# A change to a kernel

A Trainium2 kernel in raw Bass. Each change is traced through the code before it is run; then its result is given, and at the end why.

## The inputs

From the reference program:

~~~python
D_MODEL = 1024
BATCH = 1
SEQ = 1024
DEPTH = 1
DEC_BATCH = 1
DEC_SEQ = 64
PAST_LEN = 256
CHUNK = 64
N_META = 16
D_CONV = D_MODEL // 2
CONV_WIDTH = 3
RET_HEADS = 4
RET_HEAD_DIM = 128
D_RET = RET_HEADS * RET_HEAD_DIM
D_MIX = D_CONV + D_RET
D_FF = 4 * D_MODEL
ROPE_BASE = 10000.0
NORM_EPS = 1e-6
GN_EPS = 1e-5
D_IN = 3 * D_CONV + 4 * D_RET
IN_SPLITS = (D_CONV, 2 * D_CONV, 3 * D_CONV, 3 * D_CONV + D_RET, 3 * D_CONV + 2 * D_RET, 3 * D_CONV + 3 * D_RET)
kernel_name = "hymba_shortconv_retnet_stream_step"
_drawn_inputs = setup_inputs
def setup_inputs(seed: int = 0) -> dict:
    key = jax.random.key(seed)
    ks = jax.random.split(key, 14)
    f32 = jnp.float32
    return {
        "x_prompt": jax.random.normal(ks[0], (BATCH, SEQ, D_MODEL), f32),
        "x_sample": jax.random.normal(ks[1], (DEC_BATCH, DEC_SEQ, D_MODEL), f32),
        "state_conv": jax.random.normal(ks[2], (DEPTH, DEC_BATCH, CONV_WIDTH - 1, D_CONV), f32),
        "state_ret": 0.5 * jax.random.normal(ks[3], (DEPTH, DEC_BATCH, RET_HEADS, RET_HEAD_DIM, RET_HEAD_DIM), f32),
        "meta_tokens": jax.random.normal(ks[4], (N_META, D_MODEL), f32),
        "norm_mix_w": 1.0 + 0.02 * jax.random.normal(ks[5], (DEPTH, D_MODEL), f32),
        "w_in": jax.random.normal(ks[6], (DEPTH, D_MODEL, D_IN), f32) * D_MODEL ** -0.5,
        "conv_w": jax.random.normal(ks[7], (DEPTH, CONV_WIDTH, D_CONV), f32) * CONV_WIDTH ** -0.5,
        "ret_gn_w": 1.0 + 0.02 * jax.random.normal(ks[8], (DEPTH, D_RET), f32),
        "w_out": jax.random.normal(ks[9], (DEPTH, D_MIX, D_MODEL), f32) * D_MIX ** -0.5,
        "norm_ffn_w": 1.0 + 0.02 * jax.random.normal(ks[10], (DEPTH, D_MODEL), f32),
        "w_up": jax.random.normal(ks[11], (DEPTH, D_MODEL, D_FF), f32) * D_MODEL ** -0.5,
        "w_down": jax.random.normal(ks[12], (DEPTH, D_FF, D_MODEL), f32) * D_FF ** -0.5,
        "norm_final_w": 1.0 + 0.02 * jax.random.normal(ks[13], (D_MODEL,), f32),
    }
def setup_inputs(seed=0):
    import zlib
    import numpy as np
    out = dict(_drawn_inputs(seed))
    spreads = {}
    factors = {'ret_gn_w': 21.857, 'norm_ffn_w': 10.561, 'norm_final_w': 20.413, 'state_conv': 5.04}
    for name, (base, spread) in spreads.items():
        noise = np.random.default_rng([zlib.crc32(name.encode()), seed]).standard_normal(out[name].shape)
        drawn = base * np.exp(spread * noise) if base else spread * noise
        out[name] = __import__('jax').numpy.asarray(drawn.astype(out[name].dtype))
    for name, factor in factors.items():
        out[name] = (out[name] * factor).astype(out[name].dtype)
    return out
~~~

## The kernel

This version passes the check below. Parts that the changes do not touch are left out, as marked.

~~~python
from contextlib import ExitStack
import numpy as np
import concourse.bass as bass
from concourse import mybir
F32 = mybir.dt.float32
F32R = mybir.dt.float32r
ALU = mybir.AluOpType
ACT = mybir.ActivationFunctionType
P = 128
D = 1024
SEQ = 1024
SAMPLE = 64
# ... lines 13 to 16 left out
HD = 128
# ... lines 18 to 21 left out
KT = D // P
TX = META + SEQ + SAMPLE
# ... lines 24 to 27 left out
XTILES = (TX + P - 1) // P
META_AT = [META - 2, META - 1, *range(META - 2)]
SB = 384
# ... lines 31 to 41 left out
IN_BANK = {"D0": D0_BANK, "D1": D1_BANK, "P1": C21_BANK, "P6": C21_BANK, "P7": C21_BANK, "P4": C21_BANK, "P2": C11_BANK,
           "P5": C12_BANK, "P3": C12_BANK}
IN_OPENS = ["P1", "P2", "P5"]
IN_TAPS = ["P1", "P6", "P5"]
IN_SUMS = ["C11", "C22", "C12"]
I_RAW = ["A11", "A12", "A21", "A22"]
I_SUM = ["S3", "S1", "S2", "S4"]
I_HI = ["A11", "A12", "A21", "A22", "S3", "S1", "S2", "S4"]
I_LO = ["A11", "A12", "A21", "A22", "S2", "S1", "S3", "S4"]
EV_DVE = ["k.D0", "k.C11", "q.D1", "q.C22", "q.C21", "k.C12", "c.D0", "c.C11", "c.C12", "b.C21", "b.C22", "b.D1"]
EV_ACT = ["g.D0", "g.C11", "xt.D1", "xt.C22", "g.C12", "xt.C21"]
# ... lines 53 to 59 stand in the diff
BY_ACT = ["kC", "kA", "kB"]
BY_DVE = [s for s in STEPS if s not in BY_ACT]
KORDER = [0, 1, 2, 4, 5, 6, 7, 3]
# ... lines 63 to 68 left out
OPS = 7
P1, P2, P6, P5, P7, P4, P3 = range(OPS)
# ... lines 71 to 78 left out
W_RAW = {"A11": (0, 0), "A12": (0, 1), "A21": (1, 0), "A22": (1, 1)}
# ... lines 80 to 100 left out
H_OF = {P1: (0, 0), P2: (0, 0), P6: (0, 1), P3: (0, 1), P4: (1, 0), P5: (1, 1), P7: (1, 1)}
# ... lines 102 to 113 left out
def constants():
    half = HD // 2
# ... lines 116 to 134 left out
def build(nc, x_prompt, x_sample, state_conv, state_ret, meta_tokens, norm_mix_w, w_in, conv_w, ret_gn_w,
# ... lines 136 to 138 left out
    with ctx:
# ... lines 140 to 145 left out
        def sb(name, shape, at, dt=F32):
            return nc.alloc_sbuf_tensor_at(name, shape, dt, offset=at)
        xt_dram = nc.dram_tensor("xt_parts", [4, P, 4, SB], F32, kind="Internal").ap()
        tx_dram = nc.dram_tensor("tx_parts", [4, P, 4, SB], F32, kind="Internal").ap()
        r1 = region(36864 + 28672 + 2 * SLOTS * 2048)
        hn_hi = sb("hn_hi", [P, KT, TX], r1, F32R)
        hn_lo = sb("hn_lo", [P, KT, TX], r1 + 36864, F32R)
# ... lines 153 to 155 left out
        r_ih = r1 + 36864 + KT * TX * 4
# ... lines 157 to 180 left out
        y_more = sb("y_more", [P, 2, D], r_fl + 5 * 2048)
        y_first = [sb("y_first0", [P, D], r_do + P5 * 2048), sb("y_first1", [P, D], r_do + OPS * 2048 + P5 * 2048)]
        assert P7 == P5 + 1
        i_hi = {name: sb(f"i_hi_{name}", [P, 512], r_ih + 2048 * n, F32R) for n, name in enumerate(I_HI)}
        i_low = {name: r_il + 2048 * n for n, name in enumerate(["A11", "A12", "A21", "A22", "S3", "S4"])}
# ... lines 186 to 190 left out
        xr = sb("xr", [P, 4, D], r_mid + HEADS * TY * 4)
        wv_hi = sb("wv_hi", [P, KT, 512], r2, F32R)
# ... lines 193 to 198 stand in the diff
        mid = sb("mid", [P, KT, TY], r_mid)
        mid_hi = sb("mid_hi", [P, KT, TP], r2, F32R)
# ... lines 201 to 212 left out
        cw = sb("cw", [P, 3], region(12))
        hist = sb("hist", [P, 2], region(8))
# ... lines 215 to 220 stand in the diff
        r3 = place["at"]
        u = sb("u", [P, TX + 2], region((TX + 2) * 4))
        junk = sb("junk", [P, D], r3)
        cos_t = sb("cos_t", [P, TX], region(TX * 4))
        sin_t = sb("sin_t", [P, TX], region(TX * 4))
        qT = sb("qT", [P, SEQ + P], region((SEQ + P) * 4))
        kT = sb("kT", [P, SEQ + P], region((SEQ + P) * 4))
# ... lines 228 to 242 left out
        i_lo["A11"] = i_hi["S2"]
        i_lo["A12"] = i_hi["S4"]
# ... lines 245 to 251 stand in the diff
        pp = [ctx.enter_context(nc.psum_tensor(f"pp{n}", [P, 1024], F32)) for n in range(4)]
        ps = [pp[n // 2][:, n % 2 * 512:n % 2 * 512 + 512] for n in range(8)]
        def T1(t):
            return (1, 4) if t == 2 else [(2, 5), (6, 7)][t % 2]
        RET = [6, 7]
        def sem(name):
            return ctx.enter_context(nc.semaphore(name))
        eps_ready = sem("eps_ready")
# ... lines 260 to 265 stand in the diff
        v_done = sem("v_done")
        v_taken = sem("v_taken")
# ... lines 268 to 270 left out
        rope_in = sem("rope_in")
# ... lines 272 to 275 left out
        xt_done = sem("xt_done")
        hn_hi_ready = sem("hn_hi_ready")
        hn_ready = sem("hn_ready")
# ... lines 279 to 287 left out
        in_sum = sem("in_sum")
        ev_dve = sem("ev_dve")
# ... lines 290 to 296 stand in the diff
        ret_done = sem("ret_done")
        ret_act = sem("ret_act")
# ... lines 299 to 413 left out
        def tx_part(name, low):
            if name in tx_hi:
                return (tx_lo if low else tx_hi)[name][:, :, :]
            half, col = {"B11": (0, 0), "B21": (1, 0), "T1": (0, SB), "B22": (1, SB)}[name]
# ... lines 418 to 440 left out
        def h_part(p, q):
            second, nh = H_OF[p]
# ... lines 443 to 455 left out
        def x_part(name, k, low):
            if name in XT:
                return (xt_lo if low else xt_hi)[:, XT[name], k, :]
            half, col = {"B11": (0, 0), "B21": (1, 0), "T1": (0, SB), "B22": (1, SB)}[name]
# ... lines 460 to 466 left out
        LOW, HIGH = slice(0, 512), slice(512, 1024)
# ... lines 468 to 472 left out
        def _(sp):
            def load_x(t):
                if t >= 4:
                    sp.wait_ge(xt_done, 2 * (t - 3))
                for src, at, n in x_rows(X_ORDER[t]):
                    sp.dma_start(xr[at:at + n, t % 4, :], src).then_inc(x_in[t % 4], 16)
            def load_in(i, r, name, more=0):
                off = i * P + (UNITS[2 * r + (name[1] == "2")][1] + more)
                half = 4 * (name[2] == "2")
                sp.dma_start(i_raw[name][:, :].rearrange("p (k c) -> p k c", k=4),
                             w_in_t[:, half:half + 4, bass.ds(off, P)]).then_inc(iw_in[name], 16)
# ... lines 484 to 498 left out
                sp.wait_ge(ret_dve, 1 + i * len(BY_DVE) + n_dve("UC"))
                sp.dma_start(new_ret_sample[0, 0, bass.ds(i, 1), :, :].rearrange("a p c -> p (a c)"), s_new[:, :]).then_inc(s_new_out, 16)
# ... lines 501 to 508 stand in the diff
            for k in range(3, KT):
                load_wv(k)
            load_x(2)
            load_x(3)
            for name in ("A11", "A12", "A21", "A22"):
# ... lines 514 to 528 stand in the diff
            load_tx("T1")
            sp.wait_ge(v_done, XTILES)
            load_tx("T2")
            load_tx("T3")
            load_tx("T4")
            def load_out(m):
                k, nh = KORDER[m // 2], m % 2
                sp.dma_start(raw[m % 4], w_out_t[:, k, nh * 512:nh * 512 + 512]).then_inc(raw_in[m % 4], 16)
            def run(i, r):
                sp.wait_ge(in_sum, summed(i, r, "C11"))
                load_next(i, r, "A11")
                sp.wait_ge(iw_sum, n_part(I_SUM, i, r, "S4"))
                load_next(i, r, "A12")
                sp.wait_ge(blk_done, blk(i, r, "D1"))
# ... lines 543 to 546 left out
                sp.wait_ge(blk_done, blk(i, r, "P4"))
# ... lines 548 to 571 left out
            sp.dma_start(normw[:, :], norm_ffn_w[0:1, :].broadcast_to([P, D])).then_inc(normw_in, 16)
# ... lines 573 to 581 left out
            def load_w(g, name, at):
                a, half = W_RAW[name]
                sp.dma_start(fo_raw[:, at, :].rearrange("p (k c) -> p k c", k=4),
                             w_up_t[:, 4 * half:4 * half + 4, bass.ds((g * 2 + a) * P, P)]).then_inc(ww_in[name], 16)
# ... lines 586 to 607 left out
            def next_loads(g, last):
# ... lines 609 to 612 left out
                sp.wait_ge(prod_done, NPROD * g + n_prod(P2, 3))
                load_w(g + 1, "A22", W_AT["A22"])
                sp.wait_ge(f_sum_pool, 4 * g + F_SUMS.index("S4") + 1)
# ... lines 616 to 622 left out
                else:
                    sp.wait_ge(prod_done, NPROD * g + n_prod(P7, 3))
# ... lines 625 to 632 left out
            sp.dma_start(normw[:, :], norm_final_w.rearrange("(a n) -> a n", a=1).broadcast_to([P, D])).then_inc(normw_in, 16)
            def store(p, sl):
                t = FIN[p]
                dst = y_prompt[0, t * P:(t + 1) * P, :] if t < SEQ // P else y_sample[0]
                sp.dma_start(dst[:, sl], y_buf(p, rows(t), sl)).then_inc(y_out[p % 4], 16)
# ... lines 638 to 649 left out
        def _(act):
            def w_high(i, r, name):
# ... lines 652 to 658 left out
                act.activation(i_hi[name][:, :], i_raw[name][:, :], ACT.Copy).then_inc(iw_hi, 1)
# ... lines 660 to 662 left out
            def tx_high(name):
                act.wait_ge(tx_in[name], 16)
                act.activation(tx_part(name, False), tx_raw_part(name), ACT.Copy).then_inc(tx_hi_ready, 1)
            def root(t):
# ... lines 667 to 672 left out
                act.activation(small[0:n, t % 4, 1:2], small[0:n, t % 4, 0:1], ACT.Sqrt, scale=1.0 / D,
                               bias=eps[0:n, :]).then_inc(sd_ready, 1)
            def hi_half(t, b):
                n = xrows(t)
                act.wait_ge(xt_done, 2 * t + b + 1)
                at = X_ORDER[t] * P
# ... lines 679 to 687 stand in the diff
            def take_v(t):
                n = xrows(t)
                act.wait_ge(v_done, t + 1)
                if t == XTILES - 1:
                    act.wait_ge(pad_ready, 1)
                dst = v8[0:n, :, :] if t == XTILES - 1 else mid[0:n, 0:HEADS, X_ORDER[t] * P:X_ORDER[t] * P + P]
                act.activation(dst, ps[t % 2 * 3][0:n, :].rearrange("p (a c) -> p a c", a=HEADS),
                               ACT.Copy).then_inc(v_taken, 1)
# ... lines 696 to 700 left out
            hi_half(0, 0)
            root(1)
            hi_half(0, 1)
            for k in range(3, KT):
# ... lines 705 to 710 stand in the diff
            hi_parts(3)
            root(4)
            take_v(1)
            for t in range(2, XTILES):
                if t + 2 < XTILES:
                    hi_parts(t + 2)
                if t + 3 < XTILES:
                    root(t + 3)
# ... lines 719 to 724 stand in the diff
                if name == "P1":
                    act.wait_ge(iw_sum, n_part(I_SUM, i, r, "S3"))
                act.activation(i_taps[name][:, 0:SB], ps[IN_BANK[name]][:, 0:SB], ACT.Copy).then_inc(in_tap, 1)
            def evict(i, uname, what):
                un = [x[0] for x in UNITS].index(uname)
                n_bank, col, n = place_of(un, what)
                if what in IN_SUMS:
                    act.wait_ge(in_sum, summed(i, 1, what))
                else:
                    act.wait_ge(blk_done, blk(i, 1, "P4" if what == "C21" else what))
                bank = ps[n_bank]
                if uname == "g":
                    act.activation(vm(i + 4, col, n), bank[:, 0:n], ACT.Silu).then_inc(ev_act, 1)
                elif what != "D1":
                    if what == "C22":
                        act.wait_ge(ev_dve, NX + i * NX)
                    act.activation(u[:, META + col:META + col + n], bank[:, 0:n], ACT.Copy).then_inc(ev_act, 1)
                else:
                    act.wait_ge(ev_dve, NX + i * NX)
                    m = SEQ - col
                    act.activation(u[:, META + col:META + SEQ], bank[:, 0:m], ACT.Copy)
                    act.activation(u[:, META + SEQ + 2:TX + 2], bank[:, m:m + SAMPLE], ACT.Copy)
                    act.activation(u[:, META - 2:META], bank[:, m + SAMPLE:n], ACT.Copy).then_inc(ev_act, 1)
            def take_step(i, name):
# ... lines 749 to 760 left out
                elif name in ("oC", "oA", "oB"):
                    w, n = (1, SAMPLE) if name == "oC" else (4, P)
                    act.wait_ge(var_ready, i * 3 + ["oC", "oA", "oB"].index(name) + 1)
                    act.activation(small[0:n, 1, 0:w], small[0:n, 0, 0:w], ACT.Sqrt).then_inc(gsd_ready, 1)
            def tap0(i, j):
                a, w, off = [(0, SB, META - 2), (SB, SB, META - 2 + SB), (DIRECT, DW, META - 2 + DIRECT)][j]
                if j == 0:
                    act.wait_ge(ev_dve, evd(i, "c.C11"))
                    act.wait_ge(ret_done, i * NS + n_step("oB"))
                    act.wait_ge(head_in, 16 * 5 * (i + 1))
                    act.activation(u[:, META + SEQ:META + SEQ + 2], hist[:, :], ACT.Copy).then_inc(act_step, 1)
# ... lines 772 to 778 left out
            def split_out(m):
                act.wait_ge(raw_in[m % 4], 16 * (m // 4 + 1))
                if m == 0:
                    act.wait_ge(blk_done, blk(HEADS - 1, 2, "P5"))
                if m == 8:
                    act.wait_ge(blk_done, blk(HEADS - 1, 2, "P3"))
                act.activation(wo_hi[:, m // 2, m % 2 * 512:m % 2 * 512 + 512], raw[m % 4], ACT.Copy).then_inc(wo_hi_ready, 1)
            def mid_high(n):
                k = KORDER[n]
                if k < 3:
                    act.wait_ge(blk_done, blk(HEADS - 1, 2, "P6" if k < 2 else "P7"))
                elif k == 3:
                    act.wait_ge(ev_dve, evd(HEADS - 1, "b.D1"))
                elif k == 7:
                    act.wait_ge(ret_dve, 1 + len(BY_DVE) * HEADS)
                elif k > 4:
                    act.wait_ge(blk_done, blk(HEADS - 1, 2, "P4"))
                act.activation(mid_hi[:, k, 0:TY], mid[:, k, :], ACT.Copy).then_inc(mix_hi_ready, 1)
            def run(i, r, first, last):
                more = not (last and r + 1 == RUNS)
                def steps(place):
                    for name in AFTER.get((r, place), []):
                        take_step(i, name)
# ... lines 802 to 809 stand in the diff
                w_high(i, r, "S1")
                if first and r == 0:
                    tx_high("T2")
                take_tap(i, r, "P1")
                w_high(i, r, "S2")
                steps("P1")
                w_high(i, r, "S4")
                if r == 1:
                    evict(i, "g", "C11")
                steps("P2")
                if first and r == 0:
                    tx_high("T3")
# ... lines 822 to 826 left out
                steps("D1")
# ... lines 828 to 830 left out
                if first and r == 0:
                    tx_high("T4")
                take_tap(i, r, "P5")
                if r == 2:
                    tap0(i, 0)
                    if last:
                        split_out(0)
                        split_out(1)
                        mid_high(0)
# ... lines 840 to 845 stand in the diff
                    steps("P6")
                    steps("P5")
                    evict(i, "xt", "C22")
                    steps("P7")
                    evict(i, "g", "C12")
                    evict(i, "xt", "C21")
                    steps("P4")
            def iteration(i, first, last):
                for r in range(RUNS):
                    run(i, r, first, last)
            iteration(0, True, False)
# ... lines 857 to 863 stand in the diff
            def ht_hi(p):
                t = OUT_TILES[p]
                n = rows(t)
                act.wait_ge(ht_done, p + 1)
                for b in range(2):
                    act.activation(mid_hi[:, 4 * b:4 * b + 4, t * P:t * P + n],
                                   ps[HT_PAIRS[p % 2][b]][:, 0:4 * n].rearrange("p (k c) -> p k c", k=4),
                                   ACT.Copy).then_inc(ht_hi_ready, 1)
            def rms(p):
# ... lines 873 to 881 left out
                act.activation(fin[0:n, t, 2:3], fin[0:n, t, 0:1], ACT.Identity, scale=1.0 / D, bias=eps[0:n, :]).then_inc(ms2_ready, 1)
                act.wait_ge(ms2_ready, 3 * p + 3)
                act.activation(fin[0:n, t, 3:4], fin[0:n, t, 1:2], ACT.Sqrt, scale=1.0 / D, bias=fin[0:n, t, 2:3]).then_inc(sd2_ready, 1)
            def w_hi_part(g, name, first=False):
# ... lines 886 to 890 left out
                act.activation(fo_hi[:, at, :], fo_raw[:, at, :], ACT.Copy).then_inc(ww_hi, 1)
# ... lines 892 to 904 left out
            def d_hi(g, name):
# ... lines 906 to 910 left out
                act.activation(do_hi[:, i, :], do_raw[:, i, :], ACT.Copy).then_inc(d_hi_ready, 1)
            def f_hi(g, name, parts):
# ... lines 913 to 916 left out
                if name in SMALL:
                    i = SMALL.index(name)
                    act.activation(sf_hi(i), sf_raw(i), ACT.Copy).then_inc(f_hi_ready, 1)
                else:
                    act.activation(fo_hi[:, A_AT[name], :], fo_raw[:, A_AT[name], :], ACT.Copy).then_inc(f_hi_ready, 1)
# ... lines 922 to 939 left out
            def f_direct(g, a):
                act.wait_ge(up_done, NUP * g + n_up(["D0", "D1"][a]))
# ... lines 942 to 945 left out
            def f_c21(g):
                act.wait_ge(up_done, NUP * g + n_up("P4"))
# ... lines 948 to 955 left out
            def tap_copy(g, name):
# ... lines 957 to 959 left out
                act.activation(tap(name), ps[UP_BANK[name]][:, 0:SB], ACT.Copy).then_inc(tap_ready, 1)
            def xt_hi_part(name):
                act.wait_ge(xt_in[name], 16)
                act.activation(xt_part(name, xt_hi, mid_hi), xt_part(name, xt_raw, mid_lo_raw), ACT.Copy).then_inc(xt_hi_ready, 1)
# ... lines 964 to 1029 left out
            def fold(nh):
                act.activation([do_hraw, do_raw][nh][0:SAMPLE, P4, :], h[SAMPLE:P, TILES - 1, nh * 512:nh * 512 + 512],
                               ACT.Copy).then_inc(fold_in, 1)
# ... lines 1033 to 1040 left out
            def final_root(p):
# ... lines 1042 to 1044 left out
                act.activation(fin[0:n, t, 3:4], fin[0:n, t, 0:1], ACT.Sqrt, scale=1.0 / D, bias=eps[0:n, :]).then_inc(fin_sd, 1)
            def final_scale(p):
# ... lines 1047 to 1052 left out
                act.activation(y_buf(p, n, HIGH), src, ACT.Copy, scale=fin[0:n, t, 0:1]).then_inc(y_scaled, 1)
            def final_last():
# ... lines 1055 to 1059 left out
                act.activation(fin[:, t, 2:3], fin[:, t, 0:1], ACT.Identity, scale=1.0 / D, bias=eps[:, :]).then_inc(fin_step, 1)
# ... lines 1061 to 1063 left out
                act.activation(fin[:, t, 3:4], fin[:, t, 1:2], ACT.Sqrt, scale=1.0 / D, bias=fin[:, t, 2:3]).then_inc(fin_sd, 1)
                act.wait_ge(fin_weighted, 1)
                act.wait_ge(fin_rec, LAST + 1)
                act.activation(y_buf(LAST, P, HIGH), y_buf(LAST, P, HIGH), ACT.Copy, scale=fin[:, t, 0:1]).then_inc(y_last, 1)
                act.wait_ge(y_last, 1)
                act.dma_start(y_prompt[0, t * P:(t + 1) * P, HIGH], y_buf(LAST, P, HIGH)).then_inc(y_out[LAST % 4], 16)
            def last_group(g):
# ... lines 1071 to 1092 left out
                act.activation(fo_hi[:, REST, :], h[:, FIN[LAST], HIGH], ACT.Copy).then_inc(rest_hi_ready, 1)
# ... lines 1094 to 1097 left out
                act.activation(sf(3), ident[:, :], ACT.Copy).then_inc(rest_ready, 1)
# ... lines 1099 to 1109 left out
        def _(dve):
# ... lines 1111 to 1121 left out
            def w_low(i, r, name):
                dve.wait_ge(iw_hi, n_part(I_HI, i, r, name))
                uses = {"A21": "S1", "A22": "S2", "S3": "S2", "S2": "S4"}
                if name in uses:
                    dve.wait_ge(iw_sum, n_part(I_SUM, i, r, uses[name]))
                if name == "A11":
                    dve.wait_ge(blk_done, blk(i, r - 1, "P6"))
                elif name == "A12":
                    dve.wait_ge(blk_done, blk(i, r - 1, "P3"))
                dve.tensor_tensor(i_lo[name][:, :], i_raw[name][:, :], i_hi[name][:, :].bitcast(F32), ALU.subtract).then_inc(iw_ready, 1)
# ... lines 1132 to 1136 left out
            def tx_low(name, count):
                dve.wait_ge(tx_hi_ready, count)
                dve.tensor_tensor(tx_part(name, True), tx_raw_part(name), tx_part(name, False).bitcast(F32), ALU.subtract).then_inc(tx_ready, 1)
# ... lines 1140 to 1146 left out
            dve.sem_inc(ww_ready, 4)
            dve.sem_inc(f_ready, 1)
            dve.sem_inc(s_new_out, 1)
# ... lines 1150 to 1161 stand in the diff
                n = xrows(t)
                dve.wait_ge(hn_hi_ready, 2 * t + b + 1)
                sl = (slice(None), slice(4 * b, 4 * b + 4), slice(X_ORDER[t] * P, X_ORDER[t] * P + n))
                dve.tensor_tensor(hn_lo[sl], ps[T1(t)[b]][:, 0:4 * n].rearrange("p (k c) -> p k c", k=4),
                                  hn_hi[sl].bitcast(F32), ALU.subtract).then_inc(hn_ready, 1)
# ... lines 1167 to 1174 left out
            def rotary(dst, bank, col, n, at, before):
                dve.tensor_tensor(dst[:, at:at + n], bank[:, 0:n], cos_t[:, col:col + n], ALU.mult)
                dve.wait_ge(ev_dve, before)
# ... lines 1178 to 1183 stand in the diff
            lo_half(0, 0)
            wv_lo_part(2)
# ... lines 1186 to 1195 left out
            for t in range(4, XTILES):
                lo_parts(t)
                if t + 1 < XTILES:
# ... lines 1199 to 1204 stand in the diff
                    dve.wait_ge(in_tap, tapped(i, r, "P1"))
                    dve.wait_ge(blk_done, blk(i, r, "P2"))
                    dve.tensor_tensor(ps[C11_BANK][:, 0:SB], ps[C11_BANK][:, 0:SB], i_taps["P1"][:, 0:SB], ALU.add).then_inc(in_sum, 1)
                elif name == "C22":
                    dve.wait_ge(in_tap, tapped(i, r, "P5"))
                    dve.wait_ge(blk_done, blk(i, r, "P7"))
# ... lines 1211 to 1216 left out
            def evict(i, uname, what):
                un = names.index(uname)
                r = un // 2
                n_bank, col, n = place_of(un, what)
                if what in IN_SUMS:
                    dve.wait_ge(in_sum, summed(i, r, what))
                else:
                    dve.wait_ge(blk_done, blk(i, r, "P4" if what == "C21" else what))
                bank = ps[n_bank]
                if uname in ("k", "q"):
                    at = EV_DVE.index(uname + "." + what)
                    rotary(kT if uname == "k" else qT, bank, col, n, col, NX + i * NX + at).then_inc(ev_dve, 1)
                elif uname == "c":
                    dve.wait_ge(ev_act, i * len(EV_ACT) + len(EV_ACT))
                    m = min(n, SEQ - col)
                    ins = dve.tensor_tensor(u[:, META + col:META + col + m], bank[:, 0:m], u[:, META + col:META + col + m], ALU.mult)
                    if m < n:
                        dve.tensor_tensor(u[:, META + SEQ + 2:TX + 2], bank[:, m:m + SAMPLE], u[:, META + SEQ + 2:TX + 2], ALU.mult)
                        ins = dve.tensor_tensor(u[:, META - 2:META], bank[:, m + SAMPLE:n], u[:, META - 2:META], ALU.mult)
                    ins.then_inc(ev_dve, 1)
                else:
                    dve.tensor_tensor(vm(i, col, n), bank[:, 0:n], vm(i, col, n), ALU.mult).then_inc(ev_dve, 1)
# ... lines 1239 to 1251 left out
            def take_step(i, name):
# ... lines 1253 to 1276 left out
                elif name in ("oC", "oA", "oB"):
# ... lines 1278 to 1291 left out
                    dve.wait_ge(gsd_ready, i * 3 + ["oC", "oA", "oB"].index(name) + 1)
# ... lines 1293 to 1304 left out
            def split_out(m):
                dve.wait_ge(wo_hi_ready, m + 1)
                sl = (slice(None), m // 2, slice(m % 2 * 512, m % 2 * 512 + 512))
                dve.tensor_tensor(wo_lo[sl], raw[m % 4], wo_hi[sl].bitcast(F32), ALU.subtract).then_inc(wo_ready, 1)
            def mid_low(n):
                k = KORDER[n]
                dve.wait_ge(mix_hi_ready, n + 1)
                dve.tensor_tensor(mid_hi[:, k, TY:TP], mid[:, k, SEQ:TY], mid_hi[:, k, SEQ:TY].bitcast(F32), ALU.subtract)
                dve.tensor_tensor(mid_lo[:, k, 0:SEQ], mid[:, k, 0:SEQ], mid_hi[:, k, 0:SEQ].bitcast(F32), ALU.subtract).then_inc(mix_ready, 1)
            def run(i, r, first, last):
                more = not (last and r + 1 == RUNS)
                def steps(place):
                    for name in AFTER.get((r, place), []):
                        if name in BY_DVE:
# ... lines 1319 to 1350 stand in the diff
                block_sum(i, r, "C22")
                if r == 0:
                    evict(i, "q", "C22")
                steps("P7")
                if last and r == 2:
                    mid_low(0)
# ... lines 1357 to 1364 left out
                if r == 0:
                    evict(i, "q", "C21")
                    evict(i, "k", "C12")
                if r == 2:
                    evict(i, "c", "C12")
                    if last:
                        conv(i, 0)
                    evict(i, "b", "C21")
                    if last:
# ... lines 1374 to 1379 stand in the diff
                    evict(i, "b", "D1")
            def iteration(i, first, last):
                for r in range(RUNS):
                    run(i, r, first, last)
# ... lines 1384 to 1388 left out
                chain["base"] = (i - 1) * LINKS
                iteration(i, False, False)
# ... lines 1391 to 1397 stand in the diff
            def residual(p):
                t = OUT_TILES[p]
# ... lines 1400 to 1410 left out
                for nh in range(2):
                    sl = slice(nh * 512, nh * 512 + 512)
# ... lines 1413 to 1428 left out
            def ht_lo(p):
                t = OUT_TILES[p]
                n = rows(t)
                for b in range(2):
                    dve.wait_ge(ht_hi_ready, 2 * p + b + 1)
                    sl = (slice(None), slice(4 * b, 4 * b + 4), slice(t * P, t * P + n))
# ... lines 1435 to 1437 left out
            def w_lo_part(g, name, first=False):
                dve.wait_ge(ww_hi, 8 * g + (W_POS0[name] if first else W_HI.index(name) + 1))
# ... lines 1440 to 1591 left out
            def final_add(g, p, nh):
                t = FIN[p]
                sl = [LOW, HIGH][nh]
                bank = ps[FIN_PAIRS[p % 4][nh]]
                dve.wait_ge(prod_done, NPROD * g + 2 * p + nh + 2)
                if t == TILES - 1:
                    link(dve.tensor_tensor(h[0:SAMPLE, t, sl], bank[0:SAMPLE, :], h[0:SAMPLE, t, sl], ALU.add))
                    dve.tensor_tensor(h[0:SAMPLE, t, sl], bank[SAMPLE:P, :], h[0:SAMPLE, t, sl], ALU.add).then_inc(fin_add, 1)
                else:
                    dve.tensor_tensor(bank, bank, h[:, t, sl], ALU.add).then_inc(fin_add, 1)
# ... lines 1602 to 1606 left out
            def final_half(p, nh):
                t = FIN[p]
                n = rows(t)
                sl = [LOW, HIGH][nh]
# ... lines 1611 to 1616 left out
            def last_group(g):
# ... lines 1618 to 1627 left out
                for nh in range(2):
                    sl = slice(nh * 512, nh * 512 + 512)
# ... lines 1630 to 1665 left out
        def _(pool):
            def pair_parts(n):
# ... lines 1668 to 1676 left out
                for i, (second, half) in enumerate([(0, 0), (1, 1), (1, 0), (0, 1)]):
                    hi, lo = block_of(second, half)
# ... lines 1679 to 1683 left out
                pool.wait_ge(part_step, 7 * n + 6)
                pool.tensor_tensor(parts[1], parts[1], parts[0], ALU.subtract).then_inc(part_step, 1)
# ... lines 1686 to 1706 stand in the diff
                pool.wait_ge(iw_in["A11"], 16 * (i * RUNS + r + 1))
                pool.wait_ge(iw_in["A21"], 16 * (i * RUNS + r + 1))
                pool.wait_ge(blk_done, blk(i, r - 1, "P7"))
                pool.tensor_tensor(w["S3"], w["A11"], w["A21"], ALU.subtract).then_inc(iw_sum, 1)
# ... lines 1711 to 1714 left out
                pool.wait_ge(iw_sum, n_part(I_SUM, i, r, "S3"))
                pool.tensor_tensor(w["S2"], w["A22"], w["S3"], ALU.subtract).then_inc(iw_sum, 1)
# ... lines 1717 to 1719 left out
                pool.tensor_tensor(w["S4"], w["A12"], w["S2"], ALU.subtract).then_inc(iw_sum, 1)
            def group(g):
# ... lines 1722 to 1728 left out
                pool.tensor_tensor(d["T3"], b12, d["B22"], ALU.subtract).then_inc(d_sum, 1)
                pool.wait_ge(dr_in["B11"], 16 * g + 16)
                pool.tensor_tensor(d["T1"], b12, d["B11"], ALU.subtract).then_inc(d_sum, 1)
                pool.wait_ge(d_sum, 4 * g + 2)
                pool.tensor_tensor(d["T2"], d["B22"], d["T1"], ALU.subtract).then_inc(d_sum, 1)
                pool.wait_ge(dr_in["B21"], 16 * g + 16)
                pool.wait_ge(d_sum, 4 * g + 3)
                pool.tensor_tensor(d["T4"], d["B21"], d["T2"], ALU.subtract).then_inc(d_sum, 1)
                pool.wait_ge(fr_ready, 6 * g + 4)
                pool.tensor_tensor(f_s["S3"], a21, a11, ALU.subtract).then_inc(f_sum_pool, 1)
# ... lines 1739 to 1741 left out
                pool.tensor_tensor(f_s["S2"], a22, f_s["S3"], ALU.add).then_inc(f_sum_pool, 1)
                pool.wait_ge(f_sum_pool, 4 * g + 3)
                pool.tensor_tensor(f_s["S4"], a12, f_s["S2"], ALU.subtract).then_inc(f_sum_pool, 1)
# ... lines 1745 to 1747 left out
                pool.tensor_tensor(w["S3"], w["A11"], w["A21"], ALU.subtract).then_inc(ww_sum, 1)
# ... lines 1749 to 1751 left out
                pool.tensor_tensor(w["S2"], w["A22"], w["S3"], ALU.subtract).then_inc(ww_sum, 1)
                pool.wait_ge(ww_in["A12"], 16 * g + 32)
                pool.wait_ge(prod_done, NPROD * g + n_prod(P7, 3))
                pool.wait_ge(ww_sum, 4 * g + 2)
                pool.tensor_tensor(w["S4"], w["A12"], w["S2"], ALU.subtract).then_inc(ww_sum, 1)
                pool.wait_ge(prod_done, NPROD * g + n_prod(P4, 3))
# ... lines 1758 to 1762 left out
            pool.memset(kT[:, TX:SEQ + P], 0.0)
            pool.memset(qT[:, TY:SEQ + P], 0.0)
            pool.memset(smC[:, :], 0.0)
# ... lines 1766 to 1773 stand in the diff
            for n in range(PAIRS):
                pair_parts(n)
# ... lines 1776 to 1786 left out
        def _(pe):
# ... lines 1788 to 1794 left out
            def transposed_x(t):
                n = xrows(t)
# ... lines 1797 to 1802 stand in the diff
                    if k % 4 == 3:
                        last.then_inc(xt_done, 1)
            def keep_warm(parts):
                pe.matmul(ps[0][:, 0:parts * P], on[:, 0, :], on[:, 0:parts, :].rearrange("p c e -> p (c e)"), start=True, stop=True)
            def v_part(t, ks):
                n = xrows(t)
                out = ps[t % 2 * 3][0:n, :]
                for k in ks:
# ... lines 1811 to 1814 left out
                    if t == 0 and k == 0:
                        pe.wait_ge(hn_hi_ready, 1)
                        pe.matmul(out, hn_hi[:, 0, 0:P], wv_hi[:, 0, :], start=True, stop=False)
                        pe.matmul(out, hn_hi[:, 0, 0:P], wv_lo[:, 0, :], start=False, stop=False)
                        pe.wait_ge(hn_ready, 1)
                        pe.matmul(out, hn_lo[:, 0, 0:P], wv_hi[:, 0, :], start=False, stop=False)
                        continue
                    if k % 4 == 0:
                        pe.wait_ge(hn_ready, 2 * t + k // 4 + 1)
                    at = X_ORDER[t] * P
                    last = passes(out, hn_hi[:, k, at:at + n], hn_lo[:, k, at:at + n], wv_hi[:, k, :], wv_lo[:, k, :],
                                  start=k == 0, stop=k == KT - 1)
                if k == KT - 1:
                    last.then_inc(v_done, 1)
# ... lines 1829 to 1834 stand in the diff
            keep_warm(2)
            v_part(0, range(0, 3))
            transposed_x(1)
# ... lines 1838 to 1843 left out
            for t in range(2, XTILES):
# ... lines 1845 to 1848 left out
            pe.wait_ge(v_taken, XTILES - 1)
            names = [x[0] for x in UNITS]
            def bank_free(i, r, name):
                what = {"D0": "D0", "P1": "C21", "P2": "C11", "D1": "D1", "P5": "C12"}.get(name)
                if what:
                    second = what in ("D1", "C21")
                    if r == 0:
                        pe.wait_ge(ev_dve, evd_before(i, "cb"[second] + "." + what))
                    elif r == 1:
                        pe.wait_ge(ev_dve, evd(i, "kq"[second] + "." + what))
                    else:
                        pe.wait_ge(ev_act, eva(i, ["g", "xt"][second] + "." + what))
            def step(i, name):
# ... lines 1862 to 1876 left out
                elif name == "kC":
                    pe.wait_ge(ev_dve, evd(i, "k.D0"))
# ... lines 1879 to 1883 left out
                elif name in ("UA", "UB"):
                    pe.wait_ge(ret_act, i * len(BY_ACT) + n_act("kA" if name == "UA" else "kB"))
                    for c in range(4):
                        last = pe.matmul(out[:, c * HD:(c + 1) * HD], kd[:, c, :], v(c0 + c), start=True, stop=True)
                elif name == "sC":
                    pe.wait_ge(ev_dve, evd(i, "q.D1"))
# ... lines 1890 to 1899 left out
                elif name in ("oA", "oB"):
                    pe.wait_ge(ret_dve, 1 + i * len(BY_DVE) + n_dve("sA" if name == "oA" else "sB"))
# ... lines 1902 to 1907 left out
                else:
                    pe.wait_ge(ret_dve, 1 + i * len(BY_DVE) + n_dve("oA" if name == "tA" else "oB"))
# ... lines 1910 to 1923 left out
            def product(i, r, name):
                part, tokens = UP_OPERANDS[name]
                pe.wait_ge(iw_ready, n_part(I_LO, i, r, part))
                if name == "P1":
                    pe.wait_ge(v_taken, XTILES)
# ... lines 1929 to 1957 left out
            def out_part(p, i, k):
                t = OUT_TILES[p]
                for nh in range(2):
                    sl = slice(nh * 512, nh * 512 + 512)
# ... lines 1962 to 1981 left out
            for i, k in enumerate(KORDER):
                pe.wait_ge(wo_ready, 2 * i + 2)
                pe.wait_ge(mix_ready, i + 1)
                for p in range(TRIO):
                    if i == 0 and p == 0:
                        pe.wait_ge(ev_dve, evd(HEADS - 1, "c.C11"))
# ... lines 1988 to 1992 left out
            pe.wait_ge(ev_dve, evd(HEADS - 1, "b.D1"))
# ... lines 1994 to 2033 left out
            def direct(g, a):
                out = ps[UP_BANK[["D0", "D1"][a]]][:, 0:TY - DIRECT]
                if a == 0:
                    pe.wait_ge(dve_add, NDVE * (g - 1) + n_dve_add(P4, 0))
# ... lines 2038 to 2047 left out
            def up_product(g, name):
# ... lines 2049 to 2053 left out
                if name == "P1":
                    pe.wait_ge(dve_add, NDVE * (g - 1) + n_dve_add(P4, 1))
# ... lines 2056 to 2202 left out
~~~

## The check

Each version is built for the chip and then run in the instruction-level simulator with its race detector on. The run must end, and the outputs must be finite and agree with the reference within bounds. A version can fail by a data race, a semaphore race, a deadlock, NaN or inf, wrong values, a read of memory that it has not written, or a refusal by the build. The simulator fills memory that was never written with NaN and refuses most reads of bytes that still belong to an earlier tile.

## Change 1, to the kernel above

~~~diff
--- before.py
+++ after.py
@@ -53,7 +53,7 @@
 PIECES = 3
 X_ORDER = [0, 3, 1, 4, 2, 5, 6, 7, 8]
 AFTER = {(1, "D0"): ["kC"], (1, "P1"): ["kA"], (1, "P2"): ["UC"], (1, "D1"): ["UA"], (1, "P6"): ["sC"], (1, "P5"): ["sA", "oC"],
-         (1, "P7"): ["oA"], (1, "P4"): ["kB"], (2, "D0"): ["tC"], (2, "P1"): ["UB"], (2, "P2"): ["tA", "sB"], (2, "D1"): ["oB"],
+         (1, "P7"): ["oA"], (1, "P4"): ["kB"], (2, "D0"): ["tC", "UB"], (2, "P1"): ["tA"], (2, "P2"): ["sB"], (2, "D1"): ["oB"],
          (2, "P7"): ["tB"]}
 STEPS = [name for place in AFTER.values() for name in place]
 NS = len(STEPS)
@@ -193,6 +193,7 @@
         wv_lo = sb("wv_lo", [P, KT, 512], r2 + KT * 2048, F32R)
         wv_raw = sb("wv_raw", [P, KT, 512], r2 + KT * 2048)
         normx = sb("normx", [P, D], r2 + 2 * KT * 2048)
+        norm_row = sb("norm_row", [1, D], r_ih)
         tx_hi = {name: sb(f"tx_hi_{name}", [P, 4, SB], r2 + 12288 * n, F32R) for n, name in enumerate(["T2", "T3", "T4"])}
         tx_lo = {name: sb(f"tx_lo_{name}", [P, 4, SB], r2 + 12288 * n + 6144, F32R) for n, name in enumerate(["T2", "T3", "T4"])}
         tx_raw = {name: sb(f"tx_raw_{name}", [P, 4, SB], r2 + 12288 * n + 6144) for n, name in enumerate(["T2", "T3", "T4"])}
@@ -215,6 +216,7 @@
         r_f1 = region(512)
         f1_parts = sb("f1_parts", [P, P], r_f1, F32R)
         f1_raw = sb("f1_raw", [P, P], r_f1)
+        ones_row = sb("ones_row", [1, P], r_f1)
         r_conv = region(64)
         ncp = sb("ncp", [P, HEADS, 2], r_conv)
         ncs = sb("ncs", [P, HEADS, 2], r_conv + 32)
@@ -245,7 +247,7 @@
         i_taps = {name: i_raw[{"P1": "A11", "P6": "S2", "P5": "S1"}[name]] for name in IN_TAPS}
         raw = [buf[:, a:a + 512] for buf in (cos_t, sin_t) for a in (0, 512)]
         late_parts = [sb(f"late_part{n}", [P, 512], at)[:, :] for n, at in enumerate([r_kd, r_on, i_low["S1"], i_low["S2"]])]
-        h_parts = [[buf[:, a:a + 512] for buf in (qT, kT) for a in (0, 512)], late_parts]
+        h_parts = [[buf[:, a:a + 512] for buf in (qT, kT) for a in (0, 512)], late_parts, raw]
         place["at"] = r3
         h = sb("h", [P, TILES, D], region(TILES * D * 4))
         assert max(end2, place["at"]) <= nc.sbuf_usable_end, (end2, place["at"], nc.sbuf_usable_end)
@@ -260,6 +262,9 @@
         warm_ready = sem("warm_ready")
         pad_ready = sem("pad_ready")
         normx_in = sem("normx_in")
+        row_ready = sem("row_ready")
+        normx_done = sem("normx_done")
+        hraw_ready = sem("hraw_ready")
         wv_in = [sem(f"wv_in{n}") for n in range(KT)]
         wv_hi_ready = sem("wv_hi_ready")
         wv_lo_ready = sem("wv_lo_ready")
@@ -290,7 +295,7 @@
         ev_act = sem("ev_act")
         hpart_step = sem("hpart_step")
         hpart_sum = sem("hpart_sum")
-        hpart_out = [sem(f"hpart_out{n}") for n in range(2)]
+        hpart_out = sem("hpart_out")
         tx_in = {name: sem(f"tx_in_{name}") for name in ("T1", "T2", "T3", "T4")}
         tx_hi_ready = sem("tx_hi_ready")
         tx_ready = sem("tx_ready")
@@ -501,8 +506,8 @@
             def state_end(i):
                 sp.wait_ge(ret_dve, 1 + i * len(BY_DVE) + n_dve("UB"))
                 sp.dma_start(new_ret_prompt[0, 0, bass.ds(i, 1), :, :].rearrange("a p c -> p (a c)"), st[:, 8 % 5, :]).then_inc(s_end_out, 16)
+            sp.dma_start(norm_row[:, :], norm_mix_w[0:1, :]).then_inc(normx_in, 16)
             load_x(0)
-            sp.dma_start(normx[:, :], norm_mix_w[0:1, :].broadcast_to([P, D])).then_inc(normx_in, 16)
             for k in range(3):
                 load_wv(k)
             load_x(1)
@@ -514,15 +519,13 @@
                 load_in(0, 0, name)
             for t in range(4, XTILES):
                 load_x(t)
-                if t == 5:
-                    sp.dma_start(cos_t[:, :], c_cos).then_inc(rope_in, 16)
-                    sp.dma_start(sin_t[:, :], c_sin).then_inc(rope_in, 16)
             for n in range(PIECES):
                 sp.wait_ge(hpart_sum, n + 1)
                 for a in range(4):
-                    sp.dma_start(tx_dram[a, :, :, n * P:(n + 1) * P], h_parts[n % 2][a].rearrange("p (k c) -> p k c", k=4)).then_inc(hpart_out[n % 2], 16)
-            sp.wait_ge(hpart_out[0], 128)
-            sp.wait_ge(hpart_out[1], 64)
+                    sp.dma_start(tx_dram[a, :, :, n * P:(n + 1) * P], h_parts[n][a].rearrange("p (k c) -> p k c", k=4)).then_inc(hpart_out, 16)
+            sp.wait_ge(hpart_out, 64 * PIECES)
+            sp.dma_start(cos_t[:, :], c_cos).then_inc(rope_in, 16)
+            sp.dma_start(sin_t[:, :], c_sin).then_inc(rope_in, 16)
             def load_tx(name):
                 sp.dma_start(tx_raw_part(name), tx_dram[int(name[1]) - 1]).then_inc(tx_in[name], 16)
             sp.wait_ge(v_done, 6)
@@ -679,9 +682,17 @@
                 act.activation(hn_hi[:, 4 * b:4 * b + 4, at:at + n],
                                ps[T1(t)[b]][:, 0:4 * n].rearrange("p (k c) -> p k c", k=4),
                                ACT.Copy).then_inc(hn_hi_ready, 1)
+            def raw_half(t, b):
+                if t:
+                    act.wait_ge(xt_done, 2 * t + b + 1)
+                else:
+                    act.wait_ge(hn_ready, 2)
+                act.activation(h_parts[t // 2][[[0, 3], [2, 1]][t % 2][b]], ps[T1(t)[b]][:, :], ACT.Copy).then_inc(hraw_ready, 1)
             def hi_parts(t):
-                hi_half(t, 0)
-                hi_half(t, 1)
+                for b in range(2):
+                    if t < 2 * PIECES:
+                        raw_half(t, b)
+                    hi_half(t, b)
             def wv_hi_part(k):
                 act.wait_ge(wv_in[k], 16)
                 act.activation(wv_hi[:, k, :], wv_raw[:, k, :], ACT.Copy).then_inc(wv_hi_ready, 1)
@@ -705,6 +716,8 @@
                 wv_hi_part(k)
             hi_parts(1)
             root(2)
+            raw_half(0, 0)
+            raw_half(0, 1)
             take_v(0)
             root(3)
             hi_parts(2)
@@ -719,6 +732,8 @@
                 if t == 6:
                     for name in ("A11", "A12", "A21", "A22"):
                         w_high(0, 0, name)
+                if t == XTILES - 1:
+                    tx_high("T1")
                 take_v(t)
             def take_tap(i, r, name):
                 act.wait_ge(blk_done, blk(i, r, name))
@@ -802,8 +817,6 @@
                 if not (first and r == 0):
                     w_high(i, r, "A22")
                 w_high(i, r, "S3")
-                if first and r == 0:
-                    tx_high("T1")
                 if r == 1:
                     evict(i, "g", "D0")
                 steps("D0")
@@ -840,6 +853,9 @@
                         split_out(2)
                         split_out(3)
                         mid_high(1)
+                        split_out(4)
+                        split_out(5)
+                        mid_high(2)
                     tap0(i, 1)
                     tap0(i, 2)
                 if r == 1:
@@ -857,7 +873,7 @@
             with act.Fori(1, HEADS - 1) as i:
                 iteration(i, False, False)
             iteration(HEADS - 1, False, True)
-            for n in range(2, KT):
+            for n in range(3, KT):
                 split_out(2 * n)
                 split_out(2 * n + 1)
                 mid_high(n)
@@ -1150,12 +1166,13 @@
             dve.sem_inc(s_end_out, 1)
             dve.memset(eps[:, :], EPS).then_inc(eps_ready, 1)
             dve.memset(on[:, :, :], 0.0).then_inc(warm_ready, 1)
+            dve.memset(ones_row[:, :], 1.0).then_inc(row_ready, 1)
             def normed(t):
                 n = xrows(t)
                 dve.wait_ge(sd_ready, t + 1)
                 link(dve.reciprocal(small[0:n, t % 4, 2:3], small[0:n, t % 4, 1:2]))
                 if t == 0:
-                    dve.wait_ge(normx_in, 16)
+                    dve.wait_ge(row_ready, 2)
                 dve.scalar_tensor_tensor(xr[0:n, t % 4, :], xr[0:n, t % 4, :], small[0:n, t % 4, 2:3], normx[0:n, :],
                                          ALU.mult, ALU.mult).then_inc(xn_ready, 1)
             def lo_half(t, b):
@@ -1178,6 +1195,8 @@
                 dve.tensor_tensor(rot[0:64, 0:n], bank[64:128, 0:n], sin_t[0:64, col:col + n], ALU.mult)
                 link(dve.tensor_tensor(rot[64:128, 0:n], bank[0:64, 0:n], sin_t[64:128, col:col + n], ALU.mult))
                 return dve.tensor_tensor(dst[:, at:at + n], dst[:, at:at + n], rot[:, 0:n], ALU.add)
+            dve.wait_ge(normx_done, 1)
+            dve.tensor_copy(normx[:, :], pp[3][:, :]).then_inc(row_ready, 1)
             normed(0)
             wv_lo_part(0)
             wv_lo_part(1)
@@ -1199,6 +1218,7 @@
                     normed(t + 1)
             w_low(0, 0, "A11")
             w_low(0, 0, "A12")
+            tx_low("T1", 1)
             dve.wait_ge(rope_in, 32)
             def block_sum(i, r, name):
                 if name == "C11":
@@ -1319,32 +1339,41 @@
                             take_step(i, name)
                 w_low(i, r, "A21")
                 w_low(i, r, "A22")
-                if r != 1:
-                    evict(i, "kxc"[r], "D0")
+                if r == 2:
+                    evict(i, "c", "D0")
                 steps("D0")
+                steps("P1")
                 if first and r == 0:
-                    tx_low("T1", 1)
+                    evict(i, "k", "D0")
                     tx_low("T2", 2)
-                steps("P1")
                 block_sum(i, r, "C11")
                 w_low(i, r, "S2")
-                if r != 1:
-                    evict(i, "kxc"[r], "C11")
+                if r == 0 and not first:
+                    evict(i, "k", "D0")
+                elif r == 2:
+                    evict(i, "c", "C11")
                 steps("P2")
                 w_low(i, r, "S1")
+                if first and r == 0:
+                    tx_low("T3", 3)
+                    w_low(i, r, "S3")
+                    evict(i, "k", "C11")
+                    w_low(i, r, "S4")
+                    tx_low("T4", 4)
+                elif r == 0:
+                    evict(i, "k", "C11")
+                    w_low(i, r, "S3")
+                    w_low(i, r, "S4")
+                else:
+                    steps("D1")
+                    w_low(i, r, "S3")
+                    w_low(i, r, "S4")
                 if r == 0:
                     evict(i, "q", "D1")
-                steps("D1")
-                w_low(i, r, "S3")
-                w_low(i, r, "S4")
-                if first and r == 0:
-                    tx_low("T3", 3)
                 if more:
                     w_low_next(i, r, "A11")
                 steps("P6")
                 steps("P5")
-                if first and r == 0:
-                    tx_low("T4", 4)
                 if last and r == 2:
                     split_out(0)
                     split_out(1)
@@ -1374,6 +1403,9 @@
                         split_out(2)
                         split_out(3)
                         mid_low(1)
+                        split_out(4)
+                        split_out(5)
+                        mid_low(2)
                     conv(i, 1)
                     evict(i, "b", "C22")
                     conv(i, 2)
@@ -1391,7 +1423,7 @@
             assert chain["n"] == start + 2 * LINKS, chain["n"] - start
             chain.update(n=start + (HEADS - 1) * LINKS, base=0)
             iteration(HEADS - 1, False, True)
-            for n in range(2, KT):
+            for n in range(3, KT):
                 split_out(2 * n)
                 split_out(2 * n + 1)
                 mid_low(n)
@@ -1686,21 +1718,14 @@
                 pool.wait_ge(part_step, 7 * n + 7)
                 pool.tensor_tensor(parts[3], parts[3], parts[1], ALU.subtract).then_inc(part_sum, 1)
             def token_parts(n):
-                buf = h_parts[n % 2]
-                pool.wait_ge(hn_ready, 4 * n + 4)
-                if n >= 2:
-                    pool.wait_ge(hpart_out[n % 2], 64 * (n // 2))
-                for a, (second, half) in enumerate([(0, 0), (1, 1), (1, 0), (0, 1)]):
-                    sl = (slice(None), slice(4 * half, 4 * half + 4), slice((n + 3 * second) * P, (n + 3 * second + 1) * P))
-                    pool.tensor_tensor(buf[a].rearrange("p (k c) -> p k c", k=4), hn_hi[sl].bitcast(F32), hn_lo[sl].bitcast(F32),
-                                       ALU.add).then_inc(hpart_step, 1)
-                pool.wait_ge(hpart_step, 7 * n + 4)
+                buf = h_parts[n]
+                pool.wait_ge(hraw_ready, 4 * n + 4)
                 pool.tensor_tensor(buf[0], buf[2], buf[0], ALU.subtract).then_inc(hpart_step, 1)
-                pool.wait_ge(hpart_step, 7 * n + 5)
+                pool.wait_ge(hpart_step, 3 * n + 1)
                 pool.tensor_tensor(buf[2], buf[1], buf[2], ALU.subtract).then_inc(hpart_step, 1)
-                pool.wait_ge(hpart_step, 7 * n + 6)
+                pool.wait_ge(hpart_step, 3 * n + 2)
                 pool.tensor_tensor(buf[1], buf[1], buf[0], ALU.subtract).then_inc(hpart_step, 1)
-                pool.wait_ge(hpart_step, 7 * n + 7)
+                pool.wait_ge(hpart_step, 3 * n + 3)
                 pool.tensor_tensor(buf[3], buf[3], buf[1], ALU.subtract).then_inc(hpart_sum, 1)
             def weight_sums(i, r):
                 w = {name: i_raw[name][:, :] for name in I_LO}
@@ -1766,8 +1791,7 @@
             pool.memset(kdC[:, :, :], 0.0).then_inc(pad_ready, 1)
             for n in range(PIECES):
                 token_parts(n)
-            pool.wait_ge(hpart_out[0], 128)
-            pool.wait_ge(hpart_out[1], 64)
+            pool.wait_ge(hpart_out, 64 * PIECES)
             with pool.Fori(0, HEADS) as i:
                 for r in range(RUNS):
                     weight_sums(i, r)
@@ -1797,6 +1821,9 @@
                 pe.wait_ge(xn_ready, t + 1)
                 if t >= 3:
                     pe.wait_ge(hn_ready, 2 * (t - 1))
+                    pe.wait_ge(hraw_ready, 2 * min(t - 1, 6))
+                elif t == 1:
+                    pe.wait_ge(row_ready, 2)
                 for k in range(KT):
                     last = pe.transpose(ps[T1(t)[k // 4]][:, k % 4 * n:k % 4 * n + n],
                                         xr[0:n, t % 4, k * P:(k + 1) * P], ident[0:n, 0:n])
@@ -1829,6 +1856,11 @@
             pe.wait_ge(warm_ready, 1)
             keep_warm(4)
             keep_warm(2)
+            pe.wait_ge(row_ready, 1)
+            pe.wait_ge(normx_in, 16)
+            for nh in range(2):
+                last = pe.matmul(ps[6 + nh], ones_row[:, :], norm_row[:, nh * 512:nh * 512 + 512], start=True, stop=True)
+            last.then_inc(normx_done, 1)
             pe.wait_ge(ident_ready, 1)
             keep_warm(3)
             transposed_x(0)
~~~

### Trace

1. Hunks in order.
   - `AFTER`: `UB` moves to (2,"D0"), `tA` to (2,"P1").
   - `norm_row` at `r_ih`; `ones_row` at `r_f1`.
   - `h_parts` gains a third set, `raw` (in `cos_t`, `sin_t`).
   - Semaphores: `row_ready`, `normx_done`, `hraw_ready` added; the two `hpart_out` become one.
   - SP: `norm_row` load first; rope tables load after the pieces are stored.
   - ACT: `raw_half`, new `hi_parts`; `tx_high("T1")` moved before `take_v(8)`; `split_out(4)`, `split_out(5)`, `mid_high(2)` moved into the last run.
   - DVE: ones memset, `normx` copied from `pp[3]`; run order changed; the same out-split move.
   - Pool: `token_parts` subtracts only.
   - PE: two matmuls into `ps[6]`, `ps[7]`; new waits in `transposed_x`.

2. Norm row. DVE memsets `ones_row` (`row_ready` 1). PE waits `row_ready` 1 and `normx_in` 16, then multiplies fp32 [1,128] by [1,512] into banks 6 and 7, one bank each. `last.then_inc(normx_done, 1)` covers both, since the Trainium skill's TensorE page has matmuls complete in program order. DVE copies `pp[3]` to `normx`, raising `row_ready` to 2. A 1.0 product keeps the weight within fp32 accuracy. Can `row_ready` 1 be met by the copy? The copy needs `normx_done`, which needs that wait, so no. `normed(0)` waits for 2 before reading `normx`. The copy reads PSUM and writes fp32 SBUF, legal for VectorE.

3. Reuse of banks 6 and 7. `transposed_x(1)` writes them and waits `row_ready` 2, after the copy. `transposed_x(0)` uses (2,5) and t=2 uses (1,4); neither is touched.

4. Bytes of `norm_row`: 4096 at `r_ih`, which is `i_hi["A11"]` and `i_hi["A12"]`. Their first write is `w_high(0, 0, ...)` at t=6 on ACT, after waits on `v_done` that PE raises after these matmuls. `ones_row` shares `r_f1` with the `f1` buffers; no early writer of those is printed.

5. Mapping of `raw_half`. `X_ORDER` is 0,3,1,4,2,5. The removed code had buffer 0 = (first, half 0), 1 = (second, half 1), 2 = (second, half 0), 3 = (first, half 1). t=2n gives tile n into 0 and 3; t=2n+1 gives tile n+3 into 2 and 1. For n=128 the bank layout is four blocks of 128 columns, the same as `(k c)`. The values are the unsplit ones, at least as exact as hi+lo.

6. Counts of `hraw_ready`. ACT issues `hi_parts(1)` (2), then `raw_half(0, 0/1)` (4), then t=2,3 (8) and t=4,5 (12). Pool waits 4, 8, 12. `hpart_step` rises to 1,2 and 3 for n=0, and 7,8,9 for n=2, matching `3 * n + 1..3`.

7. PSUM reuse with the extra reader. t=3 writes (6,7), last read at t=1: waits `hn_ready` 4 and `hraw_ready` 4, and 4 includes both t=0 and t=1. t=4 writes (2,5), last read at t=0: 6 and 6. t=5: 8 and 8 cover t=3. t=7: 12 and 12 cover t=5. t=8: `min(7, 6)` gives 12, and t=6 has no raw half. Could ACT and DVE meet in a bank? `raw_half(t, b)` for t≥1 runs before `hi_half(t, b)`, and DVE reads only after `hn_hi_ready`. For t=0, ACT waits `hn_ready` 2, after both DVE reads. Closed.

8. Does that wait of 2 make a cycle? By then ACT has issued both halves of t=0, the high weight parts, `hi_parts(1)` and `root(2)`. `lo_half(0, 1)` needs only `hn_hi_ready` 2; the DVE work between is left out, but `normed(1)` and `normed(2)` would be fed by roots already issued. `transposed_x(3)` waits on `hraw_ready` 4, and `hi_parts(1)` needs only `transposed_x(1)`. No cycle is seen.

9. Destinations. Set 0 covers `qT`/`kT` columns 0 to 1023; Pool's memsets start at `TX` = 1104 and `TY`, both above 1024. Set 1 includes `r_on`, read by `keep_warm`: it is written by `raw_half(3, 1)` after `xt_done` 8, when PE's earlier matmuls are complete. The old writer waited `hn_ready` 8, which depends on the same transposes, so a warm matmul behind those transposes would not have been protected then either; the loop's lines are left out. `r_kd` is written at t=2; could `kdC` be there? The old Pool code wrote that part after its memset, so zeros kept there would have been lost. Set 2 lies in `cos_t` and `sin_t`, clear of `junk`, whose 4096 bytes fit in `u` (TX+2 words, 4424 bytes).

10. Rope tables. SP waits `hpart_out` 192, the total of 12 DMAs at 16 each, so no partial count can satisfy it; the DMA page's warning on shared semaphores does not bite a full-total wait. DVE waits `rope_in` 32 before `rotary` writes `kT`, which also orders the set 0 stores. The lows of `S1` and `S2` come after it as well.

11. T1 early. SP loads it after `hpart_out` 192 and `v_done` 6. ACT reaches `tx_high("T1")` at t=8 with `hi_parts(5)` issued at t=3 and eight v tiles taken, so both counts can arrive. The exact destination of `tx_part("T1")` is left out, but the load has the same `v_done` guard and Pool no longer reads `hn_hi`. DVE's `tx_low("T1", 1)` still takes the first count, with T2 at 2, T3 at 3, T4 at 4.

12. DVE order in run 0. `EV_DVE` wants k.D0, k.C11, q.D1, q.C22: first iteration k.D0, C11 sum, k.C11, q.D1; the others k.D0 after the sum, k.C11, q.D1. `I_LO` wants A21, A22, S2, S1, S3, S4: kept in each branch. Runs 1 and 2 keep `steps("D1")` before S3; c.D0 and c.C11 keep their places. Is S3's low safe before q.D1? Pool's S3 waits for P7 of the previous run. S4's low was last used in P3, and A12's low already waited for that. Link counts are unchanged.

13. Can DVE block on `tx_low("T4", 4)`? ACT's T4 precedes its P5 tap. Even if a P6 tap stands before it, P6 needs S2 and T2, both issued by DVE earlier. SP's A11 load needs the C11 sum, also issued earlier. No cycle.

14. `AFTER`. The flattened `STEPS` stays kC, kA, UC, UA, sC, sA, oC, oA, kB, tC, UB, tA, sB, oB, tB, so counts and bank parity are identical. UB needs `kB`, given by ACT at (1,"P4"), before run 2.

15. Early split. `mid_high(2)`: `KORDER[2]` = 2, so it waits P7. `mid_hi[:, 2]` covers bytes 9216 to about 13824 of `r2` (TP taken as 1152), over T2's low and T3's high parts; P6 and P7 both precede that wait in PE order. `split_out(4)` and `(5)` fall under the wait for P5, issued at m=0, and the P3 guard starts at m=8. ACT and DVE use the same order: 2, 3, mid 1, 4, 5, mid 2, then tap and conv 1. The loops then start at 3 on both. ACT's m=4 waits `raw_in` for the second fill of slot 0, which needs DVE's `split_out(0)`, issued earlier. Where SP issues `load_out(4)` is left out; if it followed a wait on a later conv there would be a cycle, and nothing printed shows one.

16. Weighing. No printed line leaves an access unordered or a count unmet. The riskiest new access is the third PSUM reader, `raw_half`, closed by its place before `hi_half` for t≥1, by `pe.wait_ge(hraw_ready, 2 * min(t - 1, 6))` and by `act.wait_ge(hn_ready, 2)`. The main residual risk is a hang at the unseen place of `load_out(4)`. The forecast is a pass.

Verdict before the run: it passes the check (chance of passing: 80 in 100).

### Result

The version passed the check. It also gave the right result on a Trainium2 chip.

## Why change 1 passed

A near version failed with a data race:

~~~text
PsumBankConflict: PSUM bank conflict (core 0): DVE READ(pp3) and the earlier Activation READ(pp3) both use PSUM bank 6, partitions 0-31, and nothing orders them: the earlier instruction is Activation instruction #18 and engine DVE is only synchronized with Activation instructions through #16.
Prior Instruction I-626 : ACT Activation out=[dt.float32@kT_123_set:[[1152, 128], [1, 512]]] in=[dt.float32@pp3_set:[[1024, 128], [1, 512]], 0, 1, 0] func=ActivationFunctionType.Copy  update:S[hraw_ready]++1
[cut]
~~~

From that version to this one:

~~~diff
--- before.py
+++ after.py
@@ -684,11 +684,14 @@
                                ACT.Copy).then_inc(hn_hi_ready, 1)
             def raw_half(t, b):
+                if t:
+                    act.wait_ge(xt_done, 2 * t + b + 1)
+                else:
+                    act.wait_ge(hn_ready, 2)
                 act.activation(h_parts[t // 2][[[0, 3], [2, 1]][t % 2][b]], ps[T1(t)[b]][:, :], ACT.Copy).then_inc(hraw_ready, 1)
             def hi_parts(t):
-                hi_half(t, 0)
-                hi_half(t, 1)
-                if t < 2 * PIECES:
-                    raw_half(t, 0)
-                    raw_half(t, 1)
+                for b in range(2):
+                    if t < 2 * PIECES:
+                        raw_half(t, b)
+                    hi_half(t, b)
             def wv_hi_part(k):
                 act.wait_ge(wv_in[k], 16)
~~~

The change adds a third reader of the transpose banks. ACT's `raw_half` reads whole banks that ACT's `hi_half` and DVE's `lo_half` also read. On trn2 two reads by different engines collide in one bank and quadrant, as the Trainium skill's PSUM page states.

For t ≥ 1, `hi_parts` issues `raw_half(t, b)` before `hi_half(t, b)`. DVE reads the bank only after `dve.wait_ge(hn_hi_ready, 2 * t + b + 1)`, an increment made by the later ACT instruction, and ScalarE's queue is strict FIFO. For t = 0, both raw copies come later, and `act.wait_ge(hn_ready, 2)` holds them until DVE has finished both halves.

The near version issued both `hi_half` calls first and `raw_half` last. Its message names an ACT Copy from pp3, bank 6, into `kT`, incrementing `hraw_ready`. By `T1` and the index table that is `raw_half(1, 0)`. DVE was synchronized only through ACT #16, likely `hi_half(1, 0)`. The raw copy was #18, so nothing ordered it against DVE's read.

The near version's t = 0 copies had no `hn_ready` wait either. The message does not report that pair, so that hazard is likely but not run alone.

On reuse, `pe.wait_ge(hraw_ready, 2 * min(t - 1, 6))` keeps PE from overwriting a bank still being copied.

The trace in hindsight. The forecast was right. Step 7 decided it: it asks whether ACT and DVE can meet in a bank and closes both cases with the right lines, including `hn_ready` 2 for t = 0. 

Step 9 is the weakest. On `r_kd` it argues that zeros "would have been lost", which concerns values, not the order of an ACT write against Pool's memset. The layout is left out, and the clean race check settles it for this build. Steps 4, 8, 9, 11, 13 and 15 rest partly on left-out lines. The pass settles the doubt about where `load_out(4)` stands and the T4 order on ACT.

To carry over. When an added ScalarE copy reads a PSUM bank and quadrant that VectorE also reads, check that something orders the two, such as the copy being issued before the ScalarE activation whose semaphore releases VectorE, or its waiting for VectorE's completion; two unordered reads also conflict.
